# A change to a kernel

A Trainium2 kernel in Tile for eight cores. Each change is traced through the code before it is run; then its result is given, and at the end why.

## The inputs

From the reference program:

~~~python
D_MODEL = 1024
BATCH = 1
SEQ = 512
DEPTH = 1
N_MEM = 256
D_MIX = D_MODEL
POOL_WIDTH = D_MIX // 2
POOL_WINDOWS = (2, 4, 8, 16)
POOL_GROUPS = len(POOL_WINDOWS)
POOL_GROUP_DIM = POOL_WIDTH // POOL_GROUPS
SGU_WIDTH = D_MIX - POOL_WIDTH
SGU_HEADS = 4
SGU_HEAD_DIM = SGU_WIDTH // SGU_HEADS
CHUNK = 128
D_IN_PROJ = POOL_WIDTH + 2 * SGU_WIDTH
XATTN_HEADS = 4
XATTN_HEAD_DIM = D_MODEL // XATTN_HEADS
D_FF = 2816
CONV_WIDTH = 3
EPS = 1e-6
ATTN_HEADS = 8
HEAD_DIM = 64
ATTN_WIDTH = ATTN_HEADS * HEAD_DIM
CONV_WIDTH_2 = D_MODEL - ATTN_WIDTH
CONV_KERNEL = 31
FFN_KERNEL = 3
BLOCK_Q = 128
IN_WIDTH = 3 * ATTN_WIDTH + 2 * CONV_WIDTH_2
_drawn_inputs = setup_float32
def setup_float32(seed=0):
    out = dict(first_inputs(seed))
    for name, value in second_inputs(seed + 1).items():
        if name != "x":
            out[name + "_2"] = value
    return out
def setup_float32(seed=0):
    import zlib
    import numpy as np
    out = dict(_drawn_inputs(seed))
    spreads = {}
    factors = {'sgu_g': 3.735,
     'sgu_b': 2.856,
     'norm_xattn_g': 8.0,
     'mem_norm_g': 7.955,
     'conv_b': 4.377,
     'norm1_g_2': 5.606,
     'q_norm_g_2': 8.0,
     'k_norm_g_2': 8.0,
     'conv_dw_b_2': 8.0,
     'conv_ln_g_2': 24.484,
     'conv_ln_b_2': 47.431,
     'norm2_g_2': 5.4,
     'ffn_dw_b_2': 31.167,
     'norm_ffn_g': 3.893}
    for name, (base, spread) in spreads.items():
        noise = np.random.default_rng([zlib.crc32(name.encode()), seed]).standard_normal(out[name].shape)
        drawn = base * np.exp(spread * noise) if base else spread * noise
        out[name] = __import__('jax').numpy.asarray(drawn.astype(out[name].dtype))
    for name, factor in factors.items():
        out[name] = (out[name] * factor).astype(out[name].dtype)
    return out
def setup_inputs():
    return {k: jnp.asarray(v).astype(jnp.bfloat16) for k, v in setup_float32(0).items()}
~~~

## The kernel

This version passes the check below. Parts that the changes do not touch are left out, as marked.

~~~python
import numpy as np
import ml_dtypes
import concourse.bass as bass
from concourse import mybir
BF = mybir.dt.bfloat16
F16 = mybir.dt.float16
F32 = mybir.dt.float32
I32 = mybir.dt.int32
A = mybir.ActivationFunctionType
O = mybir.AluOpType
AX = mybir.AxisListType
G = [list(range(8))]
EPS = 1e-6
C8 = ("core_a", "core_b", "hbm")
def input_shard_spec():
    return {
        "wk": (None, None, C8),
        "wv": (None, None, C8),
        "w_down": (None, C8, None),
        "w_down_2": (None, C8, None),
    }
def _tables():
    core = np.zeros((8, 257), np.float32)
    for c in range(8):
        core[c, 0] = 0.0 if c == 0 else 1.0
        t = np.arange(64) + 64 * c
        for g, w in enumerate((2, 4, 8, 16)):
            core[c, 1 + 64 * g:65 + 64 * g] = 1.0 / np.minimum(t + 1, w)
    m = np.zeros((2, 64, 128), np.float32)
    m[:, :, :64] = np.tril(np.ones((64, 64)))[None]
    m[1, :, 64:] = 1.0
    ident = np.eye(128, dtype=np.float32)
    negtri = -np.tril(np.ones((128, 128), np.float32))
    b = lambda v: v.astype(ml_dtypes.bfloat16)
    return core, b(m), b(np.concatenate([ident, negtri], 1))
def kernel(tc, ins, outs):
    nc = tc.nc
    out = outs[0]
    PE, V, S, P, Q = nc.tensor, nc.vector, nc.scalar, nc.gpsimd, nc.sync
    t_core, t_mask, t_sq = _tables()
    d_core = nc.inline_tensor(t_core)
    d_mask = nc.inline_tensor(t_mask)
    d_sq = nc.inline_tensor(t_sq)
    with (
        tc.sbuf_pool(name="sb", bufs=1) as sb,
        tc.sbuf_pool(name="wk", bufs=2) as wk,
        tc.psum_pool(name="ps", bufs=8) as pp,
    ):
        r_kv = sb.tile([128, 8, 768], F16, name="r_kv")
        r_h = [sb.tile([128, 2048], F16, name=f"r_h{i}") for i in range(2)]
        r_rs = sb.tile([128, 8, 64], F32, name="r_rs")
        r_dn = [sb.tile([128, 8, 2, 64], F16, name=f"r_dn{i}") for i in range(4)]
        r_at = sb.tile([128, 8, 64], F16, name="r_at")
        allr = [r_kv, *r_h, r_rs, *r_dn, r_at]
        with tc.collective(replica_groups=G, shared_outs=[t[:] for t in allr], sems=26) as cc:
            sems = list(cc.sems)
            def gather(dst, src, pat=None):
                n = len(src.shape)
                f = " ".join("abcd"[: n - 1])
                pat = pat or f"R p {f} -> S p R {f}"
                sem = sems.pop()
                inc = cc.remote_dma_broadcast_einops(dst, src, remote_sem=sem, repeat=pat)
                cc.wait_inc(sem, inc, acquire=[dst])
            def alltoall(dst, src):
                n = len(src.shape)
                f = " ".join("abcd"[: n - 2])
                sem = sems.pop()
                inc = cc.remote_dma_broadcast_einops(
                    dst, src, remote_sem=sem, rearrange=f"R p S {f} -> S p R {f}")
                cc.wait_inc(sem, inc, acquire=[dst])
            _body(tc, nc, ins, out, sb, wk, pp, gather, alltoall, d_core, d_mask, d_sq,
                  r_kv, r_h, r_rs, r_dn, r_at)
def _body(tc, nc, ins, out, sb, wk, pp, gather, alltoall, d_core, d_mask, d_sq,
          r_kv, r_h, r_rs, r_dn, r_at):
    rh2 = [t[:].rearrange("p (k r t) -> p k r t", r=8, k=4) for t in r_h]
    r_o = [t[0:64, :].bitcast(BF).rearrange("p (r f) -> p r f", r=8) for t in r_h] + \
          [r_kv[0:64].rearrange("p r f -> p (r f)")[:, 2048 * i:2048 * i + 2048].bitcast(BF).rearrange("p (r f) -> p r f", r=8)
           for i in range(2)]
    PE, V, S, P, Q = nc.tensor, nc.vector, nc.scalar, nc.gpsimd, nc.sync
    def psum(shape, dt=F32):
        return pp.tile(shape, dt, name="bank", tag="bank")
    def mm(o, l, r, s, e, **k):
        PE.matmul(o, lhsT=l, rhs=r, start=s, stop=e, **k)
    p1cm = tc.sbuf_pool(name="p1", bufs=1)
    p1 = p1cm.__enter__()
# ... lines 86 to 89 left out
    w_in = [sb.tile([128, 8, 512], BF, name=f"w_in{i}") for i in range(3)]
    w_v, w_p, w_u = w_in
    def load_in(eng, i):
        c = (1024, 0, 512)[i]
        for h in range(2):
            eng.dma_start(out=w_in[i][:, 4 * h:4 * h + 4, :],
                          in_=ins["w_in"][0, 512 * h:512 * h + 512, c:c + 512].rearrange("(k p) f -> p k f", p=128))
    va = sb.tile([32, 128], BF, name="va")
    sqt = sb.tile([128, 256], BF, name="sqt")
    S.dma_start(out=sqt[:], in_=d_sq[:, :])
    for i, n in enumerate(["norm_mix_g", "mem_norm_g", "norm_xattn_g"]):
        S.dma_start(out=va[8 * i:8 * i + 8, :], in_=rows(ins[n][0]))
    S.dma_start(out=va[24:28, :], in_=rows(ins["sgu_g"][0]))
    S.dma_start(out=va[28:32, :], in_=rows(ins["pool_scale"][0]))
    load_in(S, 0)
    xa = p1.tile([128, 1024], BF, name="xa")
    xh = p1.tile([16, 1024], BF, name="xh")
# ... lines 107 to 110 left out
    load_in(S, 2)
    identb = sqt[:, 0:128]
    ppid = P.partition_id()
    ppar = ppid % 2
    core = p1.tile([128, 257], F32, name="core")
    P.dma_start(out=core[:], in_=d_core[bass.ds(ppid, 1), :].broadcast_to([128, 257]))
    swt = p1.tile([64, 4, 128], BF, name="swt")
    sw = ins["sgu_w"][0]
    P.dma_start(out=swt[:, :, 0:64], in_=sw[:, bass.ds(ppar * 64, 64), bass.ds(ppar * 64, 64)].rearrange("h t s -> t h s"))
    P.dma_start(out=swt[:, :, 64:128], in_=sw[:, bass.ds(ppar * 64, 64), bass.ds((1 - ppar) * 64, 64)].rearrange("h t s -> t h s"))
    mskt = p1.tile([64, 128], BF, name="mskt")
    P.dma_start(out=mskt[:], in_=d_mask[bass.ds(ppar, 1), :, :].rearrange("o t s -> (o t) s"))
    sgb = p1.tile([128, 4, 64], BF, name="sgb")
    P.dma_start(out=sgb[:], in_=ins["sgu_b"][0:1, :, bass.ds(ppar * 64, 64)].broadcast_to([128, 4, 64]))
    pw = p1.tile([128, 4, 128], BF, name="pw")
    P.dma_start(out=pw[:], in_=ins["pool_w"][0].rearrange("g c d -> c g d"))
    va1 = sb.tile([34, 128], BF, name="va1")
    V.memset(va1[:], 0.0)
    vb = sb.tile([33, 128], BF, name="vb")
    V.memset(vb[:], 0.0)
    cv = p1.tile([4, 3, 384], BF, name="cv")
# ... lines 132 to 148 left out
    ]
    def some(n):
        for _ in range(n):
            o, i = small.pop(0)
            Q.dma_start(out=o, in_=i)
    memt = p1.tile([128, 2, 1024], BF, name="memt")
    Q.dma_start(out=memt[:], in_=ins["mem"][0].rearrange("(b p) f -> p b f", p=128))
    w_k = p1.tile([128, 8, 128], BF, name="w_k")
    Q.dma_start(out=w_k[:], in_=ins["wk"][0].rearrange("(k p) f -> p k f", p=128))
    w_v2 = p1.tile([128, 8, 128], BF, name="w_v2")
    Q.dma_start(out=w_v2[:], in_=ins["wv"][0].rearrange("(k p) f -> p k f", p=128))
    some(2)
    def big(n, tag=None):
        w = sb.tile([128, 8, 1024], BF, name=n, tag=tag or n)
        for i in range(2):
            Q.dma_start(out=w[:, 4 * i:4 * i + 4, :],
                        in_=ins[n][0, 512 * i:512 * i + 512, :].rearrange("(k p) f -> p k f", p=128))
            some(3)
        return w
# ... lines 168 to 171 left out
    for i in range(2):
        w = sb.tile([128, 4, 1024], BF, name=f"wo{i}", tag=f"w_in{i}")
        Q.dma_start(out=w[:], in_=ins["wo"][0, 512 * i:512 * i + 512, :].rearrange("(k p) f -> p k f", p=128))
        w_o.append(w)
    def load_up(up, i):
        if i == 0:
            wt_ = sb.tile([128, 2, 8, 352], BF, name="wu0", tag="w_out")
            wu = [wt_[:, g] for g in range(2)]
        else:
            wu = [sb.tile([128, 8, 352], BF, name=f"wu{i}{g}", tag=f"w_in{g}") for g in range(2)]
            for t in wu:
                after_ag(t[0:1, 0, 0:1])
            wu = [t[:] for t in wu]
        for g in range(2):
            Q.dma_start(out=wu[g], in_=ins[up][0, :, bass.ds(pid * 352 + g * 2816, 352)].rearrange("(k p) f -> p k f", p=128))
        return wu
    def load_dn(dn, i):
        wd = sb.tile([128, 3, 1024], BF, name=f"wd{i}", tag=["w_in2", "wd1"][i])
        after_ag(wd[0:1, 0, 0:1])
        Q.dma_start(out=wd[:, 0:2, :], in_=ins[dn][0, 0:256, :].rearrange("(k p) f -> p k f", p=128))
        Q.dma_start(out=wd[0:96, 2, :], in_=ins[dn][0, 256:352, :])
        return wd
    def after_ag(ap):
        V.tensor_copy(ap, r_rs[0:1, 0, 0:1])
    wu1 = load_up("w_up", 0)
    identh = sb.tile([128, 128], F16, name="identh")
    identf = sb.tile([128, 128], F32, name="identf")
    V.tensor_copy(identh[:], identb)
    V.tensor_copy(identf[:], identb)
    ntri = sb.tile([128, 128], F16, name="ntri")
    nones = sb.tile([128, 128], F16, name="nones")
    V.tensor_copy(ntri[:], sqt[:, 128:256])
    V.memset(nones[:], -1.0)
    nident = sb.tile([128, 128], F16, name="nident")
    V.tensor_scalar(out=nident[:], in0=identb, scalar1=-1.0, scalar2=None, op0=O.mult)
    onesf = sb.tile([128, 128], F32, name="onesf")
    V.memset(onesf[:], 1.0)
    onesb = sb.tile([128, 128], BF, name="onesb")
    V.memset(onesb[:], 1.0)
    onesh = sb.tile([128, 128], F16, name="onesh")
    V.memset(onesh[:], 1.0)
    def mm_(o, l, r, s, e):
        return PE.matmul(o, lhsT=l, rhs=r, start=s, stop=e)
    def warm(n):
        t = psum([128, 512])
        for i in range(n):
            tc.keep_in_program_order(mm_(t[:], onesb[:], wz[:], True, True))
    wz = p1.tile([128, 512], BF, name="wz")
    V.memset(wz[:], 0.0)
    warm(9)
    pva = psum([128, 32], BF)
    PE.transpose(pva[:], va[:], identb[0:32, 0:32])
    ga = sb.tile([128, 32], F32, name="ga")
    V.tensor_copy(ga[:], pva[:])
    g_mix, g_mem, g_xa = (ga[:, 8 * i:8 * i + 8] for i in range(3))
    sgu_g, pscale = ga[:, 24:28], ga[:, 28:32]
    def rsqrt(dst, src, shape, scale, eps=EPS):
        n = shape[-1] if len(shape) == 2 else None
        m = wk.tile(shape, F32, name="rs_m")
        V.tensor_scalar(out=m[:], in0=src, scalar1=scale, scalar2=eps, op0=O.mult, op1=O.add)
        y = wk.tile(shape, F32, name="rs_y")
        ii = wk.tile(shape, I32, name="rs_i")
        V.tensor_scalar(out=ii[:], in0=m[:].bitcast(I32), scalar1=1, scalar2=None, op0=O.arith_shift_right)
        V.tensor_scalar(out=y[:].bitcast(I32), in0=ii[:], scalar1=-1.0, scalar2=float(0x5f3759df), op0=O.mult, op1=O.add)
        a = wk.tile(shape, F32, name="rs_a")
        for it in range(2):
            V.tensor_tensor(a[:], y[:], y[:], op=O.mult)
            V.scalar_tensor_tensor(out=a[:], in0=a[:], scalar=-0.5, in1=m[:], op0=O.mult, op1=O.mult)
            V.scalar_tensor_tensor(out=(dst if it == 1 else y[:]), in0=a[:], scalar=1.5, in1=y[:], op0=O.add, op1=O.mult)
    def bc(ap, n):
        return ap.unsqueeze(2).broadcast_to([ap.shape[0], ap.shape[1], n])
    def bcm(ap, k):
        return ap.unsqueeze(1).broadcast_to([ap.shape[0], k, ap.shape[1]])
    def pair(pool, name, n=64, dt=F32, tag=None):
        return [pool.tile([128, 4, n], dt, name=f"{name}{i}", tag=f"{tag or name}{i}") for i in range(2)]
    def table(func, after):
        t = wk.tile([1, 1], F32, name="tbl")
        S.activation(t[:], after[0:1, 0:1], func)
    def hsl(i):
        return slice(4 * i, 4 * i + 4)
    table(A.Gelu, onesf)
    junk = p1.tile([128, 1024], BF, name="junk")
    ssa = sb.tile([128, 2], F32, name="ssa")
    V.memset(ssa[:], 0.0)
    S.activation(junk[:], xa[:], A.Square, accum_out=ssa[:, 0:1])
    S.activation(junk[0:16, :], xh[:], A.Square, accum_out=ssa[0:16, 1:2])
    rsa = sb.tile([128, 2], F32, name="rsa")
    pxa = [psum([128, 4, 128], BF) for _ in range(2)]
    pxh = psum([128, 8, 16], BF)
    for k in range(8):
        PE.transpose(pxa[k // 4][:, k % 4, :], xa[:, 128 * k:128 * k + 128], identb)
    for k in range(8):
        PE.transpose(pxh[:, k, :], xh[:, 128 * k:128 * k + 128], identb[0:16, 0:16])
    warm(9)
    x32 = pair(p1, "x32", 144)
    xgh = pair(p1, "xgh", 144, F16)
    xgl = pair(p1, "xgl", 144, F16)
    for i in range(2):
        V.tensor_tensor(x32[i][:, :, 16:144], pxa[i][:], bc(g_mix[:, hsl(i)], 128), op=O.mult)
        V.tensor_tensor(x32[i][:, :, 0:16], pxh[:, hsl(i)], bc(g_mix[:, hsl(i)], 16), op=O.mult)
        S.copy(xgh[i][:], x32[i][:])
        V.tensor_tensor(xgl[i][:], x32[i][:], xgh[i][:], op=O.subtract)
    rsqrt(rsa[:], ssa[:], [128, 2], 1.0 / 1024)
    V.tensor_scalar(out=rsa[0:16, 1:2], in0=rsa[0:16, 1:2], scalar1=core[0:16, 0:1], scalar2=None, op0=O.mult)
    xT = pair(p1, "xT")
    for i in range(2):
        S.copy(xT[i][:], pxa[i][:, :, 0:64])
    XA = [(xgh[0], k) for k in range(4)] + [(xgl[0], k) for k in range(4)] + \
         [(xgh[1], 4 + k) for k in range(4)] + [(xgl[1], 4 + k) for k in range(4)]
# ... lines 281 to 283 left out
    vg = p1.tile([128, 512], F32, name="vg")
    S.activation(vg[:], pv[:], A.Gelu, scale=rsa[:, 0:1])
    st = sb.tile([128, 6], F32, name="st")
    V.bn_stats(st[:], vg[:])
    mv = sb.tile([128, 2], F32, name="mv")
    V.bn_aggr(mv[:], st[:])
    rv = sb.tile([128, 1], F32, name="rv")
    rsqrt(rv[:], mv[:, 1:2], [128, 1], 1.0)
    nmv = sb.tile([128, 1], F32, name="nmv")
    V.scalar_tensor_tensor(out=nmv[:], in0=mv[:, 0:1], scalar=-1.0, in1=rv[:], op0=O.mult, op1=O.mult)
    vh = p1.tile([128, 512], F16, name="vh")
    vl = p1.tile([128, 512], F16, name="vl")
    S.activation(vh[:], vg[:], A.Identity, scale=rv[:, 0:1], bias=nmv[:, 0:1])
    V.tensor_scalar(out=vg[:], in0=vg[:], scalar1=rv[:, 0:1], scalar2=nmv[:, 0:1], op0=O.mult, op1=O.add)
    V.tensor_tensor(vl[:], vg[:], vh[:], op=O.subtract)
    dg = p1.tile([128, 80], F32, name="dg")
    V.tensor_scalar(out=dg[0:64, 16:80], in0=identf[0:64, 0:64], scalar1=rsa[0:64, 0:1], scalar2=None, op0=O.mult)
    V.tensor_scalar(out=dg[0:16, 0:16], in0=identf[0:16, 0:16], scalar1=rsa[0:16, 1:2], scalar2=None, op0=O.mult)
# ... lines 302 to 304 left out
    rb = p1.tile([128, 80], F32, name="rb")
# ... lines 306 to 310 left out
    swT = p1.tile([128, 4, 64], BF, name="swT")
# ... lines 312 to 320 left out
    wk32 = p1.tile([128, 8, 128], F32, name="wk32")
    wkh = p1.tile([128, 8, 128], F16, name="wkh")
    wkl = p1.tile([128, 8, 128], F16, name="wkl")
    wvg = p1.tile([128, 8, 128], F16, name="wvg")
# ... lines 325 to 328 left out
    ssm = sb.tile([128, 2], F32, name="ssm")
    for b in range(2):
        tc.keep_in_program_order(S.activation(junk[:], memt[:, b, :], A.Square, accum_out=ssm[:, b:b + 1]))
    rsm = sb.tile([128, 2], F32, name="rsm")
# ... lines 333 to 339 left out
    p32 = p1.tile([128, 4, 80], F32, name="p32")
    V.tensor_tensor(p32[:], ppp[:], bcm(rb[:], 4), op=O.mult)
    s2 = p1.tile([128, 4, 80], F32, name="s2")
    s4 = p1.tile([128, 4, 80], F32, name="s4")
    s8 = p1.tile([128, 4, 80], F32, name="s8")
# ... lines 345 to 347 left out
    d32 = p1.tile([128, 4, 64], F32, name="d32")
# ... lines 349 to 355 left out
    dh = p1.tile([128, 4, 64], F16, name="dh")
    dl = p1.tile([128, 4, 64], F16, name="dl")
    S.copy(dh[:], d32[:])
    V.tensor_tensor(dl[:], d32[:], dh[:], op=O.subtract)
    u32 = p1.tile([128, 4, 64], F32, name="u32")
# ... lines 361 to 364 left out
    dgm = p1.tile([128, 2, 128], F32, name="dgm")
    prm = psum([128, 2, 128])
    for b in range(2):
        V.tensor_scalar(out=dgm[:, b], in0=identf[:], scalar1=rsm[:, b:b + 1], scalar2=None, op0=O.mult)
        mm(prm[:, b], onesf[:], dgm[:, b], True, True)
    rmb = p1.tile([128, 256], F32, name="rmb")
    V.tensor_copy(rmb[:], prm[:].rearrange("p b t -> p (b t)"))
    s_kv = p1.tile([128, 768], F16, name="s_kv")
# ... lines 373 to 388 left out
    z32 = p1.tile([128, 4, 64], F32, name="z32")
# ... lines 390 to 393 left out
    yl = pair(p1, "yl", 64, F16)
    def split(hi, lo, src):
        S.copy(hi[:], src[:])
        V.tensor_tensor(lo[:], src[:], hi[:], op=O.subtract)
# ... lines 398 to 400 left out
    split(yh[1], yl[1], y32[1])
    def wsel(w, k):
        return w[k // 4][:, k % 4, :] if isinstance(w, list) else w[:, k, :]
    def proj(w, *acts):
        ps = [psum([128, 4, 64]) for _ in range(2)]
        for kh in range(2):
            for m in range(8):
                for ai, act in enumerate(acts):
                    for k in range(4):
                        mm(ps[m // 4][:, m % 4, :], wsel(w, 4 * kh + k)[:, 128 * m:128 * m + 128], act[kh][:, k, :],
                           kh == 0 and m % 4 == 0 and ai == 0 and k == 0, kh == 1 and ai == len(acts) - 1 and k == 3,
                           skip_group_check=True)
        return ps
    def sumsq(h32, pool_, name):
        q = pair(wk, "sq", 64, BF)
        ps = psum([128, 64])
        for i in range(2):
            S.activation(q[i][:], h32[i][:], A.Square)
            for k in range(4):
                mm(ps[:], onesb[:], q[i][:, k, :], i == 0 and k == 0, i == 1 and k == 3)
        return ps
    k32 = p1.tile([128, 256], F32, name="k32")
    V.tensor_tensor(k32[:], pk[:], rmb[:], op=O.mult)
    S.copy(s_kv[:, 0:256], k32[:])
    V.tensor_tensor(s_kv[:, 256:512], k32[:], s_kv[:, 0:256], op=O.subtract)
    gather(r_kv[:], s_kv[:])
    ph = proj(w_out, yh, yl)
    h1 = pair(p1, "h1")
    t32 = pair(p1, "t32", tag="x32")
    ah = pair(p1, "ah", 64, F16)
    al = pair(p1, "al", 64, F16)
    for i in range(2):
        V.tensor_tensor(h1[i][:], ph[i][:], xT[i][:], op=O.add)
        V.tensor_tensor(t32[i][:], h1[i][:], bc(g_xa[:, hsl(i)], 64), op=O.mult)
        split(ah[i], al[i], t32[i])
    pva1 = psum([128, 34], BF)
    PE.transpose(pva1[:], va1[:], identb[0:34, 0:34])
    ga1 = sb.tile([128, 34], F32, name="ga1")
    V.tensor_copy(ga1[:], pva1[:])
    g_ffn, g_fin, g_n1, g_n2 = (ga1[:, 8 * i:8 * i + 8] for i in range(4))
    gq, gk = ga1[0:64, 32:33], ga1[0:64, 33:34]
    pvb = psum([128, 34], BF)
    PE.transpose(pvb[:, 0:33], vb[:], identb[0:33, 0:33])
    gb = sb.tile([128, 33], F32, name="gb")
    V.tensor_copy(gb[:], pvb[:, 0:33])
    W = (128, 128, 96)
    pcv = psum([128, 9, 4], BF)
    for g in range(3):
        for j in range(3):
            PE.transpose(pcv[:, 3 * g + j, :], cv[:, g, 128 * j:128 * j + 128], identb[0:4, 0:4])
    gc = sb.tile([128, 9, 4], F32, name="gc")
    V.tensor_copy(gc[:], pcv[:])
    pss = sumsq(h1, p1, "h1")
    pq = proj(w_q, ah, al)
    rq = p1.tile([128, 64], F32, name="rq")
    rsqrt(rq[:], pss[:], [128, 64], 1.0 / 1024)
    q32 = pair(p1, "q32")
    qh = pair(p1, "qh", 64, F16)
    ql = pair(p1, "ql", 64, F16)
    for i in range(2):
        V.scalar_tensor_tensor(out=q32[i][:], in0=pq[i][:], scalar=1.0 / 16, in1=bcm(rq[:], 4), op0=O.mult, op1=O.mult)
        split(qh[i], ql[i], q32[i])
    nmx = sb.tile([128, 2], F32, name="nmx")
    sme = sb.tile([128, 2], F32, name="sme")
    rse = sb.tile([128, 2], F32, name="rse")
    e16 = [p1.tile([128, 256], F16, name=f"e16{i}") for i in range(2)]
    prT = [p1.tile([128, 2, 128], F16, name=f"prT{i}") for i in range(2)]
    oh = pair(p1, "oh", 64, F16)
    pscs = [psum([128, 256]) for _ in range(2)]
    for hp in range(2):
        for hh in range(2):
# ... lines 472 to 474 left out
            for d in range(2):
                kt = 2 * h + d
                for qa, ko in ((qh, 0), (qh, 256), (ql, 0)):
                    mm(o_, qa[hp][:, kt % 4, :], r_kv[:, kt, ko:ko + 256], n == 0, n == 5)
                    n += 1
    for hp in range(2):
        c = slice(hp, hp + 1)
        V.tensor_reduce(nmx[:, c], pscs[hp][:], axis=AX.X, op=O.max, negate=True)
        S.activation(e16[hp][:], pscs[hp][:], A.Exp, bias=nmx[:, c], accum_out=sme[:, c])
    for hp in range(2):
        c = slice(hp, hp + 1)
        V.reciprocal(rse[:, c], sme[:, c])
        V.tensor_scalar(out=e16[hp][:], in0=e16[hp][:], scalar1=rse[:, c], scalar2=None, op0=O.mult)
# ... lines 488 to 506 left out
    p2cm = tc.sbuf_pool(name="p2", bufs=1, reuse_waits="tile")
    p2 = p2cm.__enter__()
    def send_h(i, h32, g):
        for hf in range(2):
            s = p2.tile([128, 4, 64], F16, name=f"s_h{i}{hf}")
            V.tensor_tensor(s[:], h32[hf][:], bc(g[:, hsl(hf)], 64), op=O.mult)
            gather(rh2[hf], s[:], "R p k t -> S p k R t")
        ps = sumsq(h32, p2, f"x{i}")
        s_rs = p2.tile([128, 64], F32, name=f"s_rs{i}")
        rsqrt(s_rs[:], ps[:], [128, 64], 1.0 / 1024)
        gather(r_rs[:], s_rs[:])
    hs = [p2.tile([128, 514], F16, name=f"hs{i}") for i in range(4)]
    for t in hs:
        P.memset(t[:, 0:2], 0.0)
    def ffn(i, wu, wd, first, done):
# ... lines 522 to 524 left out
        for j in range(3):
# ... lines 526 to 533 left out
            for g in range(2 if first else 1):
                h_ = hs[(2 * j + g) % 4]
                V.tensor_tensor(h_[0:w, 2:514], pu_[g][0:w, :], rbc[0:w], op=O.mult)
                ps = psum([128, 512])
                for k in range(3):
                    mm(ps[0:w, :], dgc[0:w, ((g if first else 2) * 3 + j) * 3 + k, 0:w], h_[0:w, k:k + 512], k == 0, k == 2)
                pc.append(ps)
            sg = wk.tile([128, 512], F16, name="sg")
            a_ = p2.tile([128, 512], F16, name=f"act{j}")
            S.activation(sg[0:w], pc[0][0:w, :], A.Silu, bias=gc[0:w, (0 if first else 6) + j, 3:4])
            if first:
                V.scalar_tensor_tensor(out=a_[0:w], in0=pc[1][0:w, :], scalar=gc[0:w, 3 + j, 3:4], in1=sg[0:w],
                                       op0=O.add, op1=O.mult)
            else:
                gr = wk.tile([128, 512], F32, name="gr")
                V.tensor_tensor(gr[0:w], sg[0:w], rbc[0:w], op=O.mult)
                V.tensor_tensor(a_[0:w], pu_[1][0:w, :], gr[0:w], op=O.mult)
            act.append(a_)
        for pc_ in range(4):
            sd = p2.tile([128, 8, 2, 64], F16, name=f"s_dn{pc_}")
            for m in range(2):
                mt = 2 * pc_ + m
                ps = psum([128, 8, 64])
                for j in range(3):
                    w = W[j]
                    mm(ps[:], wd[0:w, j, 128 * mt:128 * mt + 128], act[j][0:w], j == 0, j == 2)
                if m % 2:
                    V.tensor_copy(sd[:, :, m, :], ps[:])
                else:
                    S.copy(sd[:, :, m, :], ps[:])
            alltoall(r_dn[pc_][:], sd[:])
        for pc_ in range(4):
            done(pc_, r_dn[pc_])
    send_h(0, h2, g_ffn)
    dgc = sb.tile([128, 27, 128], BF, name="dgc")
    for g in range(3):
        for j in range(3):
            w = W[j]
            for k in range(3):
                V.tensor_scalar(out=dgc[0:w, (g * 3 + j) * 3 + k, 0:w], in0=sqt[0:w, 0:w],
                                scalar1=gc[0:w, 3 * g + j, k:k + 1], scalar2=None, op0=O.mult)
    wd1 = load_dn("w_down", 0)
    w_i2 = sb.tile([128, 8, 5, 64], BF, name="w_i2")
    after_ag(w_i2[0:1, 0, 0, 0:1])
    for g in range(5):
        Q.dma_start(out=w_i2[:, :, g, :], in_=ins["w_in_2"][0, :, bass.ds(pid * 64 + g * 512, 64)].rearrange("(k p) f -> p k f", p=128))
    w_o2 = sb.tile([128, 8, 1024], BF, name="w_o2", tag="wq")
    after_ag(w_o2[0:1, 0, 0:1])
    Q.dma_start(out=w_o2[0:64], in_=ins["w_out_2"][0, 0:512, :].rearrange("(k p) f -> p k f", p=64))
    Q.dma_start(out=w_o2[64:128], in_=ins["w_out_2"][0, 512:1024, :].rearrange("(k p) f -> p k f", p=64))
    wu2 = load_up("w_up_2", 1)
    id2 = sb.tile([128, 64], BF, name="id2")
    V.tensor_tensor(id2[:], sqt[:, 0:64], sqt[:, 64:128], op=O.add)
    dgd = sb.tile([128, 16, 64], BF, name="dgd")
    for j in range(16):
        (V, P)[j % 2].tensor_scalar(out=dgd[:, j, :], in0=id2[:], scalar1=gb[:, j:j + 1], scalar2=None, op0=O.mult)
    wd2 = load_dn("w_down_2", 1)
    res = [psum([128, 4, 64]) for _ in range(2)]
    def reduce1(pc_, rd):
        for r in range(8):
            mm(res[pc_ // 2][:, 2 * (pc_ % 2):2 * (pc_ % 2) + 2, :], identh[:], rd[:, r], r == 0, r == 7, skip_group_check=True)
    ffn(0, wu1, wd1, True, reduce1)
    h3 = pair(p2, "h3")
    gg = sb.tile([128, 8], F32, name="gg")
# ... lines 598 to 601 left out
    for i in range(2):
        V.tensor_tensor(h3[i][:], res[i][:], h2[i][:], op=O.add)
        s = p2.tile([128, 4, 64], F16, name=f"s_h1{i}")
        V.tensor_tensor(s[:], h3[i][:], bc(gg[:, hsl(i)], 64), op=O.mult)
        gather(rh2[i], s[:], "R p k t -> S p k R t")
    for i in range(2):
        V.tensor_tensor(hg[i][:], h3[i][:], bc(g_fin[:, hsl(i)], 64), op=O.mult)
        for j, t in enumerate((h3, hg)):
            for d in range(2):
                S.activation(q2[j][i][:, :, 64 * d:64 * d + 64], t[i][:], A.Square)
            for k in range(4):
                mm(pcl[:, j:j + 1], q2[j][i][:, k, :], onesb[:, 0:1], i == 0 and j == 0 and k == 0, i == 1 and k == 3,
                   skip_group_check=True)
    am = p2.tile([128, 1], F32, name="am")
    V.tensor_scalar(out=am[:], in0=pcl[:, 0:1], scalar1=1.0 / 1024, scalar2=EPS, op0=O.mult, op1=O.add)
    V.tensor_scalar(out=am[:], in0=am[:], scalar1=EPS * 1024, scalar2=None, op0=O.mult)
    V.tensor_tensor(am[:], am[:], pcl[:, 1:2], op=O.add)
    s_rs = p2.tile([128, 64], F32, name="s_rs1")
    V.memset(s_rs[:], 0.0)
    rsqrt(s_rs[:, 0:1], am[:], [128, 1], 1.0 / 1024, 0.0)
    gather(r_rs[:], s_rs[:])
    pf = sumsq(h3, p2, "h3")
    rf = p2.tile([128, 64], F32, name="rf")
    rsqrt(rf[:], pf[:], [128, 64], 1.0 / 1024)
    x2 = pair(p2, "x2")
    for i in range(2):
        V.tensor_tensor(x2[i][:], hg[i][:], bcm(rf[:], 4), op=O.mult)
    rcol = p2.tile([128, 4], F32, name="rcol")
    V.tensor_copy(rcol[0:64, :], r_rs[0:64, 0::2, 0])
    V.tensor_copy(rcol[64:128, :], r_rs[64:128, 1::2, 0])
    qk = p2.tile([128, 4, 2, 64], F32, name="qk")
    vt = p2.tile([128, 4, 64], F16, name="vt")
    sgm = p2.tile([128, 4, 64], F32, name="sgm")
    cc2 = p2.tile([128, 4, 2, 64], F16, name="cc2")
    for b in range(4):
        ps = psum([128, 5, 64])
        for k in range(8):
            mm(ps[:], r_h[k // 4][:, 512 * (k % 4) + 128 * b:512 * (k % 4) + 128 * b + 128], w_i2[:, k], k == 0, k == 7)
        S.activation(sgm[:, b], ps[:, 4, :], A.Sigmoid, scale=rcol[:, b:b + 1])
        V.tensor_scalar(out=qk[:, b], in0=ps[:, 0:2, :], scalar1=rcol[:, b:b + 1], scalar2=None, op0=O.mult)
        V.tensor_scalar(out=vt[:, b], in0=ps[:, 2, :], scalar1=rcol[:, b:b + 1], scalar2=None, op0=O.mult)
        V.scalar_tensor_tensor(out=cc2[:, b, 0], in0=ps[:, 3, :], scalar=rcol[:, b:b + 1], in1=sgm[:, b], op0=O.mult, op1=O.mult)
        P.tensor_copy(cc2[:, b, 1], cc2[:, b, 0])
    sqk = p2.tile([128, 8, 64], F32, name="sqk")
    qk8 = qk[:].rearrange("p b t d -> p (b t) d")
    V.tensor_tensor(sqk[:], qk8, qk8, op=O.mult)
    ssq = p2.tile([128, 8], F32, name="ssq")
    V.tensor_reduce(ssq[:], sqk[:], axis=AX.X, op=O.add)
    rqk = p2.tile([128, 8], F32, name="rqk")
    rsqrt(rqk[:], ssq[:], [128, 8], 1.0 / 64)
    qkn = p2.tile([128, 8, 64], F16, name="qkn")
    V.tensor_tensor(qkn[:], qk8, bc(rqk[:], 64), op=O.mult)
    pqt = psum([64, 2, 4, 128], F16)
    for b in range(4):
        for t in range(2):
            PE.transpose(pqt[:, t, b, :], qkn[:, 2 * b + t, :], identh[:])
    qT = p2.tile([64, 512], F16, name="qT")
    kT = p2.tile([64, 512], F16, name="kT")
    V.tensor_scalar(out=qT[:], in0=pqt[:, 0].rearrange("p b t -> p (b t)"), scalar1=gq, scalar2=0.125, op0=O.mult, op1=O.mult)
    S.activation(kT[:], pqt[:, 1].rearrange("p b t -> p (b t)"), A.Copy, scale=gk)
    pct = psum([128, 4, 128], F16)
    for b in range(4):
        PE.transpose(pct[:, b, :], cc2[:, b].rearrange("p a d -> p (a d)"), identh[:])
    cpad = p2.tile([128, 544], F16, name="cpad")
    P.memset(cpad[:, 0:30], 0.0)
    P.memset(cpad[:, 540:544], 0.0)
    S.copy(cpad[0:64, 30:542], pct[0:64].rearrange("p b t -> p (b t)"))
    V.tensor_copy(cpad[64:128, 29:541], pct[64:128].rearrange("p b t -> p (b t)"))
    s_at = p2.tile([128, 8, 64], F16, name="s_at")
    pzs, sps, sls = [], [], []
    for j in range(4):
        n = 512 - 128 * j
        ps = psum([128, 512])
        mm(ps[:, 0:n], kT[:, 128 * j:128 * j + 128], qT[:, 128 * j:512], True, False, skip_group_check=True)
        sp = p2.tile([128, 512], F16, name=f"sp{j}")
        sf = wk.tile([128, 512], F32, name="sf")
        S.activation(sf[:, 0:n], ps[:, 0:n], A.Softplus)
        if n > 128:
            V.tensor_copy(sp[:, 128:n], sf[:, 128:n])
        P.affine_select(out=sp[:, 0:128], in_=sf[:, 0:128], pattern=[[1, 128]], base=0, channel_multiplier=-1,
                        compare_op=O.is_gt, fill=0.0)
        sl = p2.tile([128, 512], F16, name=f"sl{j}")
        V.tensor_tensor(sl[:, 0:n], sf[:, 0:n], sp[:, 0:n], op=O.subtract)
        pzs.append(ps)
        sps.append(sp)
        sls.append(sl)
    pat = psum([128, 512])
    wts = []
    for j in range(4):
        n = 512 - 128 * j
        mm(pzs[j][:, 0:n], ntri[:], sps[j][:, 0:n], False, False, skip_group_check=True)
        mm(pzs[j][:, 0:n], nident[:], sls[j][:, 0:n], False, j == 3, skip_group_check=True)
        for j2 in range(j + 1, 4):
            n2 = 512 - 128 * j2
            mm(pzs[j][:, 128 * (j2 - j):n], nones[:], sps[j2][:, 0:n2], False, j2 == 3, skip_group_check=True)
        wt = p2.tile([128, 512], F16, name=f"wt{j}")
        V.tensor_scalar(out=pzs[j][:, 0:128], in0=pzs[j][:, 0:128], scalar1=0.0, scalar2=None, op0=O.min)
        S.activation(wt[:, 0:n], pzs[j][:, 0:n], A.Exp)
        P.affine_select(out=wt[:, 0:128], in_=wt[:, 0:128], pattern=[[1, 128]], base=0, channel_multiplier=-1,
                        compare_op=O.is_gt, fill=0.0)
        wts.append(wt)
    for j in range(4):
        n = 512 - 128 * j
        mm(pat[0:64, 128 * j:512], vt[:, j, :], wts[j][:, 0:n], j == 0, j == 3, skip_group_check=True)
    S.copy(s_at[0:64], pat[0:64].rearrange("p (s t) -> p s t", s=8))
    pcv = psum([128, 512])
    for j in range(16):
        mm(pcv[64:128, :], dgd[:, j, :], cpad[:, 2 * j:2 * j + 512], j == 0, j == 15)
    S.activation(s_at[64:128], pcv[64:128].rearrange("p (s t) -> p s t", s=8), A.Identity, bias=gb[64:128, 16:17])
    alltoall(r_at[:], s_at[:])
    hi = slice(64, 128)
    pmn = psum([128, 64])
    for r in range(8):
        mm(pmn[hi, :], onesh[hi, 0:64], r_at[hi, r, :], r == 0, r == 7)
    mean = p2.tile([128, 64], F32, name="mean")
    V.tensor_scalar(out=mean[hi], in0=pmn[hi], scalar1=1.0 / 512, scalar2=None, op0=O.mult)
    xc = p2.tile([128, 8, 64], F32, name="xc")
    V.tensor_tensor(xc[hi], r_at[hi], bcm(mean[hi], 8), op=O.subtract)
    xq = p2.tile([128, 8, 64], BF, name="xq")
    S.activation(xq[hi], xc[hi], A.Square)
    pvr = psum([128, 64])
    for r in range(8):
        mm(pvr[hi, :], onesb[hi, 0:64], xq[hi, r, :], r == 0, r == 7)
    rl = p2.tile([128, 64], F32, name="rl")
    m_ = p2.tile([128, 64], F32, name="m_")
    V.memset(m_[0:64], 1.0)
    V.tensor_copy(m_[hi], pvr[hi])
    rsqrt(rl[:], m_[:], [128, 64], 1.0 / 512)
    V.tensor_tensor(xc[hi], xc[hi], bcm(rl[hi], 8), op=O.mult)
    for r in range(8):
        S.activation(r_at[hi, r, :], xc[hi, r, :], A.Silu, scale=gb[hi, 17 + r:18 + r], bias=gb[hi, 25 + r:26 + r])
    px = proj(w_o2, [r_at[:, hsl(i)] for i in range(2)])
    x3 = pair(p2, "x3")
    x3h = pair(p2, "x3h", 64, F16)
    for i in range(2):
        V.tensor_tensor(x3[i][:], px[i][:], x2[i][:], op=O.add)
        P.tensor_copy(x3h[i][:], x3[i][:])
    send_h(2, x3, g_n2)
    def finish(pc_, rd):
        pt = psum([64, 2, 128])
        for m in range(2):
            mt = 2 * pc_ + m
            for r in range(8):
                mm(pt[:, m, :], rd[:, r, m, :], identh[:], r == 0, False)
            mm(pt[:, m, :], x3h[mt // 4][:, mt % 4, :], identh[:], False, True)
        s_o = p2.tile([64, 256], BF, name=f"s_o{pc_}")
        V.tensor_copy(s_o[:], pt[:].rearrange("p m f -> p (m f)"))
        gather(r_o[pc_], s_o[:])
        (Q, S)[pc_ % 2].dma_start(out=out[0, :, 256 * pc_:256 * pc_ + 256].rearrange("(r p) f -> p r f", p=64), in_=r_o[pc_])
    ffn(2, wu2, wd2, False, finish)
    p2cm.__exit__(None, None, None)
~~~

## The check

Each version is built for the chip and then run in the instruction-level simulator with its race detector on. The run must end, and the outputs must be finite and agree with the reference within bounds. A version can fail by a data race, a semaphore race, a deadlock, NaN or inf, wrong values, a read of memory that it has not written, or a refusal by the build. The simulator fills memory that was never written with NaN and refuses most reads of bytes that still belong to an earlier tile. Tile gives a tile its slot at its first write; tiles of one tag take their slots in the order in which the code first writes them, while other ready work may be reordered; a deadlock over slots is found when the kernel is built.

## Change 1, to the kernel above

~~~diff
--- before.py
+++ after.py
@@ -50,9 +50,10 @@
         r_h = [sb.tile([128, 2048], F16, name=f"r_h{i}") for i in range(2)]
         r_rs = sb.tile([128, 8, 64], F32, name="r_rs")
         r_dn = [sb.tile([128, 8, 2, 64], F16, name=f"r_dn{i}") for i in range(4)]
-        r_at = sb.tile([128, 8, 64], F16, name="r_at")
-        allr = [r_kv, *r_h, r_rs, *r_dn, r_at]
-        with tc.collective(replica_groups=G, shared_outs=[t[:] for t in allr], sems=26) as cc:
+        r_at = sb.tile([64, 8, 64], F16, name="r_at")
+        r_cv = sb.tile([128, 8, 64], F16, name="r_cv")
+        allr = [r_kv, *r_h, r_rs, *r_dn, r_at, r_cv]
+        with tc.collective(replica_groups=G, shared_outs=[t[64:128] if t is r_cv else t[:] for t in allr], sems=26) as cc:
             sems = list(cc.sems)
             def gather(dst, src, pat=None):
                 n = len(src.shape)
@@ -69,9 +70,9 @@
                     dst, src, remote_sem=sem, rearrange=f"R p S {f} -> S p R {f}")
                 cc.wait_inc(sem, inc, acquire=[dst])
             _body(tc, nc, ins, out, sb, wk, pp, gather, alltoall, d_core, d_mask, d_sq,
-                  r_kv, r_h, r_rs, r_dn, r_at)
+                  r_kv, r_h, r_rs, r_dn, r_at, r_cv)
 def _body(tc, nc, ins, out, sb, wk, pp, gather, alltoall, d_core, d_mask, d_sq,
-          r_kv, r_h, r_rs, r_dn, r_at):
+          r_kv, r_h, r_rs, r_dn, r_at, r_cv):
     rh2 = [t[:].rearrange("p (k r t) -> p k r t", r=8, k=4) for t in r_h]
     r_o = [t[0:64, :].bitcast(BF).rearrange("p (r f) -> p r f", r=8) for t in r_h] + \
           [r_kv[0:64].rearrange("p r f -> p (r f)")[:, 2048 * i:2048 * i + 2048].bitcast(BF).rearrange("p (r f) -> p r f", r=8)
@@ -245,8 +246,8 @@
     def pair(pool, name, n=64, dt=F32, tag=None):
         return [pool.tile([128, 4, n], dt, name=f"{name}{i}", tag=f"{tag or name}{i}") for i in range(2)]
     def table(func, after):
-        t = wk.tile([1, 1], F32, name="tbl")
-        S.activation(t[:], after[0:1, 0:1], func)
+        t = wk.tile([128, 1], F32, name="tbl")
+        S.activation(t[0:after.shape[0]], after[:, 0:1], func, scale=0.0)
     def hsl(i):
         return slice(4 * i, 4 * i + 4)
     table(A.Gelu, onesf)
@@ -438,11 +439,15 @@
     ga1 = sb.tile([128, 34], F32, name="ga1")
     V.tensor_copy(ga1[:], pva1[:])
     g_ffn, g_fin, g_n1, g_n2 = (ga1[:, 8 * i:8 * i + 8] for i in range(4))
-    gq, gk = ga1[0:64, 32:33], ga1[0:64, 33:34]
+    gqk = sb.tile([64, 1], F32, name="gqk")
+    V.tensor_tensor(gqk[:], ga1[0:64, 32:33], ga1[0:64, 33:34], op=O.mult)
+    gqk = gqk[:, 0:1]
     pvb = psum([128, 34], BF)
     PE.transpose(pvb[:, 0:33], vb[:], identb[0:33, 0:33])
     gb = sb.tile([128, 33], F32, name="gb")
     V.tensor_copy(gb[:], pvb[:, 0:33])
+    lnh = sb.tile([128, 16], F32, name="lnh")
+    V.tensor_scalar(out=lnh[:], in0=gb[:, 17:33], scalar1=0.5, scalar2=None, op0=O.mult)
     W = (128, 128, 96)
     pcv = psum([128, 9, 4], BF)
     for g in range(3):
@@ -570,8 +575,9 @@
         for j in range(3):
             w = W[j]
             for k in range(3):
-                V.tensor_scalar(out=dgc[0:w, (g * 3 + j) * 3 + k, 0:w], in0=sqt[0:w, 0:w],
-                                scalar1=gc[0:w, 3 * g + j, k:k + 1], scalar2=None, op0=O.mult)
+                tc.keep_in_program_order((V, V, P)[j].tensor_scalar(
+                    out=dgc[0:w, (g * 3 + j) * 3 + k, 0:w], in0=sqt[0:w, 0:w],
+                    scalar1=gc[0:w, 3 * g + j, k:k + 1], scalar2=None, op0=O.mult))
     wd1 = load_dn("w_down", 0)
     w_i2 = sb.tile([128, 8, 5, 64], BF, name="w_i2")
     after_ag(w_i2[0:1, 0, 0, 0:1])
@@ -586,7 +592,7 @@
     V.tensor_tensor(id2[:], sqt[:, 0:64], sqt[:, 64:128], op=O.add)
     dgd = sb.tile([128, 16, 64], BF, name="dgd")
     for j in range(16):
-        (V, P)[j % 2].tensor_scalar(out=dgd[:, j, :], in0=id2[:], scalar1=gb[:, j:j + 1], scalar2=None, op0=O.mult)
+        tc.keep_in_program_order(P.tensor_scalar(out=dgd[:, j, :], in0=id2[:], scalar1=gb[:, j:j + 1], scalar2=None, op0=O.mult))
     wd2 = load_dn("w_down_2", 1)
     res = [psum([128, 4, 64]) for _ in range(2)]
     def reduce1(pc_, rd):
@@ -618,6 +624,7 @@
     V.tensor_tensor(am[:], am[:], pcl[:, 1:2], op=O.add)
     s_rs = p2.tile([128, 64], F32, name="s_rs1")
     V.memset(s_rs[:], 0.0)
+    V.tensor_scalar(out=s_rs[:, 1:2], in0=am[:], scalar1=1.0 / 1024, scalar2=None, op0=O.mult)
     rsqrt(s_rs[:, 0:1], am[:], [128, 1], 1.0 / 1024, 0.0)
     gather(r_rs[:], s_rs[:])
     pf = sumsq(h3, p2, "h3")
@@ -626,65 +633,91 @@
     x2 = pair(p2, "x2")
     for i in range(2):
         V.tensor_tensor(x2[i][:], hg[i][:], bcm(rf[:], 4), op=O.mult)
-    rcol = p2.tile([128, 4], F32, name="rcol")
-    V.tensor_copy(rcol[0:64, :], r_rs[0:64, 0::2, 0])
-    V.tensor_copy(rcol[64:128, :], r_rs[64:128, 1::2, 0])
-    qk = p2.tile([128, 4, 2, 64], F32, name="qk")
+    rcol = p2.tile([128, 2, 4], F32, name="rcol")
+    for j in range(2):
+        for d in range(2):
+            V.tensor_copy(rcol[64 * d:64 * d + 64, j, :], r_rs[64 * d:64 * d + 64, d::2, j])
+    rhalf = p2.tile([128, 4], F32, name="rhalf")
+    V.tensor_scalar(out=rhalf[:], in0=rcol[:, 0, :], scalar1=0.5, scalar2=None, op0=O.mult)
+    def in2(g0, n):
+        ps = [psum([128, 2, n, 64]) for _ in range(2)]
+        for kh in range(2):
+            for b in range(4):
+                for k in range(4):
+                    mm(ps[b // 2][:, b % 2], r_h[kh][:, 512 * k + 128 * b:512 * k + 128 * b + 128],
+                       w_i2[:, 4 * kh + k, g0:g0 + n], kh == 0 and b % 2 == 0 and k == 0, kh == 1 and k == 3,
+                       skip_group_check=True)
+        return ps
+    pqk = in2(0, 2)
+    pvab = in2(2, 3)
+    sqk = [p2.tile([128, 4, 64], F32, name=f"sqk{i}") for i in range(2)]
+    ssq = p2.tile([128, 8], F32, name="ssq")
+    for i in range(2):
+        S.activation(sqk[i][:], pqk[i][:].rearrange("p b t d -> p (b t) d"), A.Square)
+        V.tensor_reduce(ssq[:, 4 * i:4 * i + 4], sqk[i][:], axis=AX.X, op=O.add)
+    ssm2 = p2.tile([128, 4, 2], F32, name="ssm2")
+    V.scalar_tensor_tensor(out=ssm2[:], in0=bc(rcol[:, 1, :], 2), scalar=64.0 * EPS,
+                           in1=ssq[:].rearrange("p (b t) -> p b t", t=2), op0=O.mult, op1=O.add)
+    rqk = p2.tile([128, 8], F32, name="rqk")
+    rsqrt(rqk[:], ssm2[:].rearrange("p b t -> p (b t)"), [128, 8], 1.0 / 64, 0.0)
+    qkn = [p2.tile([128, 4, 64], F16, name=f"qkn{i}") for i in range(2)]
+    for i in range(2):
+        V.tensor_tensor(qkn[i][:], pqk[i][:].rearrange("p b t d -> p (b t) d"), bc(rqk[:, 4 * i:4 * i + 4], 64), op=O.mult)
     vt = p2.tile([128, 4, 64], F16, name="vt")
-    sgm = p2.tile([128, 4, 64], F32, name="sgm")
-    cc2 = p2.tile([128, 4, 2, 64], F16, name="cc2")
-    for b in range(4):
-        ps = psum([128, 5, 64])
-        for k in range(8):
-            mm(ps[:], r_h[k // 4][:, 512 * (k % 4) + 128 * b:512 * (k % 4) + 128 * b + 128], w_i2[:, k], k == 0, k == 7)
-        S.activation(sgm[:, b], ps[:, 4, :], A.Sigmoid, scale=rcol[:, b:b + 1])
-        V.tensor_scalar(out=qk[:, b], in0=ps[:, 0:2, :], scalar1=rcol[:, b:b + 1], scalar2=None, op0=O.mult)
-        V.tensor_scalar(out=vt[:, b], in0=ps[:, 2, :], scalar1=rcol[:, b:b + 1], scalar2=None, op0=O.mult)
-        V.scalar_tensor_tensor(out=cc2[:, b, 0], in0=ps[:, 3, :], scalar=rcol[:, b:b + 1], in1=sgm[:, b], op0=O.mult, op1=O.mult)
-        P.tensor_copy(cc2[:, b, 1], cc2[:, b, 0])
-    sqk = p2.tile([128, 8, 64], F32, name="sqk")
-    qk8 = qk[:].rearrange("p b t d -> p (b t) d")
-    V.tensor_tensor(sqk[:], qk8, qk8, op=O.mult)
-    ssq = p2.tile([128, 8], F32, name="ssq")
-    V.tensor_reduce(ssq[:], sqk[:], axis=AX.X, op=O.add)
-    rqk = p2.tile([128, 8], F32, name="rqk")
-    rsqrt(rqk[:], ssq[:], [128, 8], 1.0 / 64)
-    qkn = p2.tile([128, 8, 64], F16, name="qkn")
-    V.tensor_tensor(qkn[:], qk8, bc(rqk[:], 64), op=O.mult)
-    pqt = psum([64, 2, 4, 128], F16)
+    th = [p2.tile([128, 2, 64], F32, name=f"th{i}") for i in range(2)]
+    cg = [p2.tile([128, 2, 64], F16, name=f"cg{i}") for i in range(2)]
+    for i in range(2):
+        for b in range(2):
+            S.activation(th[i][:, b], pvab[i][:, b, 2, :], A.Tanh, scale=rhalf[:, 2 * i + b:2 * i + b + 1])
+        V.scalar_tensor_tensor(out=th[i][:], in0=th[i][:], scalar=1.0, in1=pvab[i][:, :, 1, :], op0=O.add, op1=O.mult)
+        V.tensor_tensor(cg[i][:], th[i][:], bc(rhalf[:, 2 * i:2 * i + 2], 64), op=O.mult)
+    table(A.Softplus, th[1][:, 1])
+    for i in range(2):
+        V.tensor_tensor(vt[:, 2 * i:2 * i + 2], pvab[i][:, :, 0, :], bc(rcol[:, 0, 2 * i:2 * i + 2], 64), op=O.mult)
+    qT = p2.tile([64, 512], F16, name="qT")
+    kT = p2.tile([64, 512], F16, name="kT")
+    pqt = [psum([64, 4, 128], F16) for _ in range(2)]
     for b in range(4):
         for t in range(2):
-            PE.transpose(pqt[:, t, b, :], qkn[:, 2 * b + t, :], identh[:])
-    qT = p2.tile([64, 512], F16, name="qT")
-    kT = p2.tile([64, 512], F16, name="kT")
-    V.tensor_scalar(out=qT[:], in0=pqt[:, 0].rearrange("p b t -> p (b t)"), scalar1=gq, scalar2=0.125, op0=O.mult, op1=O.mult)
-    S.activation(kT[:], pqt[:, 1].rearrange("p b t -> p (b t)"), A.Copy, scale=gk)
+            PE.transpose(pqt[t][:, b, :], qkn[b // 2][:, 2 * (b % 2) + t, :], identh[:])
+    S.copy(kT[:], pqt[1][:].rearrange("p b t -> p (b t)"))
+    V.tensor_scalar(out=qT[:], in0=pqt[0][:].rearrange("p b t -> p (b t)"), scalar1=gqk, scalar2=0.125, op0=O.mult, op1=O.mult)
+    pzs, sps, sls = [], [], []
+    for j in range(4):
+        n = 512 - 128 * j
+        ps = psum([128, 512])
+        mm(ps[:, 0:n], kT[:, 128 * j:128 * j + 128], qT[:, 128 * j:512], True, False, skip_group_check=True)
+        pzs.append(ps)
     pct = psum([128, 4, 128], F16)
     for b in range(4):
-        PE.transpose(pct[:, b, :], cc2[:, b].rearrange("p a d -> p (a d)"), identh[:])
+        for d in range(2):
+            PE.transpose(pct[64 * d:64 * d + 64, b, :], cg[b // 2][:, b % 2, :], identh[:])
     cpad = p2.tile([128, 544], F16, name="cpad")
     P.memset(cpad[:, 0:30], 0.0)
     P.memset(cpad[:, 540:544], 0.0)
     S.copy(cpad[0:64, 30:542], pct[0:64].rearrange("p b t -> p (b t)"))
     V.tensor_copy(cpad[64:128, 29:541], pct[64:128].rearrange("p b t -> p (b t)"))
-    s_at = p2.tile([128, 8, 64], F16, name="s_at")
-    pzs, sps, sls = [], [], []
     for j in range(4):
         n = 512 - 128 * j
-        ps = psum([128, 512])
-        mm(ps[:, 0:n], kT[:, 128 * j:128 * j + 128], qT[:, 128 * j:512], True, False, skip_group_check=True)
         sp = p2.tile([128, 512], F16, name=f"sp{j}")
-        sf = wk.tile([128, 512], F32, name="sf")
-        S.activation(sf[:, 0:n], ps[:, 0:n], A.Softplus)
+        sf = p2.tile([128, 512], F32, name=f"sf{j}")
+        S.activation(sf[:, 0:n], pzs[j][:, 0:n], A.Softplus)
         if n > 128:
             V.tensor_copy(sp[:, 128:n], sf[:, 128:n])
         P.affine_select(out=sp[:, 0:128], in_=sf[:, 0:128], pattern=[[1, 128]], base=0, channel_multiplier=-1,
                         compare_op=O.is_gt, fill=0.0)
         sl = p2.tile([128, 512], F16, name=f"sl{j}")
         V.tensor_tensor(sl[:, 0:n], sf[:, 0:n], sp[:, 0:n], op=O.subtract)
-        pzs.append(ps)
         sps.append(sp)
         sls.append(sl)
+    table(A.Exp, sf[:])
+    pcv = psum([128, 512])
+    for j in range(16):
+        mm(pcv[64:128, :], dgd[:, j, :], cpad[:, 2 * j:2 * j + 512], j == 0, j == 15)
+    hi = slice(64, 128)
+    s_cv = p2.tile([128, 8, 64], F16, name="s_cv")
+    S.activation(s_cv[hi], pcv[hi].rearrange("p (s t) -> p s t", s=8), A.Identity, bias=gb[hi, 16:17])
+    alltoall(r_cv[hi], s_cv[hi])
     pat = psum([128, 512])
     wts = []
     for j in range(4):
@@ -703,20 +736,16 @@
     for j in range(4):
         n = 512 - 128 * j
         mm(pat[0:64, 128 * j:512], vt[:, j, :], wts[j][:, 0:n], j == 0, j == 3, skip_group_check=True)
-    S.copy(s_at[0:64], pat[0:64].rearrange("p (s t) -> p s t", s=8))
-    pcv = psum([128, 512])
-    for j in range(16):
-        mm(pcv[64:128, :], dgd[:, j, :], cpad[:, 2 * j:2 * j + 512], j == 0, j == 15)
-    S.activation(s_at[64:128], pcv[64:128].rearrange("p (s t) -> p s t", s=8), A.Identity, bias=gb[64:128, 16:17])
-    alltoall(r_at[:], s_at[:])
-    hi = slice(64, 128)
+    s_at = p2.tile([64, 8, 64], F16, name="s_at")
+    S.copy(s_at[:], pat[0:64].rearrange("p (s t) -> p s t", s=8))
+    alltoall(r_at[0:64], s_at[:])
     pmn = psum([128, 64])
     for r in range(8):
-        mm(pmn[hi, :], onesh[hi, 0:64], r_at[hi, r, :], r == 0, r == 7)
+        mm(pmn[hi, :], onesh[hi, 0:64], r_cv[hi, r, :], r == 0, r == 7)
     mean = p2.tile([128, 64], F32, name="mean")
     V.tensor_scalar(out=mean[hi], in0=pmn[hi], scalar1=1.0 / 512, scalar2=None, op0=O.mult)
     xc = p2.tile([128, 8, 64], F32, name="xc")
-    V.tensor_tensor(xc[hi], r_at[hi], bcm(mean[hi], 8), op=O.subtract)
+    V.tensor_tensor(xc[hi], r_cv[hi], bcm(mean[hi], 8), op=O.subtract)
     xq = p2.tile([128, 8, 64], BF, name="xq")
     S.activation(xq[hi], xc[hi], A.Square)
     pvr = psum([128, 64])
@@ -728,9 +757,19 @@
     V.tensor_copy(m_[hi], pvr[hi])
     rsqrt(rl[:], m_[:], [128, 64], 1.0 / 512)
     V.tensor_tensor(xc[hi], xc[hi], bcm(rl[hi], 8), op=O.mult)
-    for r in range(8):
-        S.activation(r_at[hi, r, :], xc[hi, r, :], A.Silu, scale=gb[hi, 17 + r:18 + r], bias=gb[hi, 25 + r:26 + r])
-    px = proj(w_o2, [r_at[:, hsl(i)] for i in range(2)])
+    V.tensor_tensor(xc[hi], xc[hi], bc(lnh[hi, 0:8], 64), op=O.mult)
+    V.tensor_tensor(xc[hi], xc[hi], bc(lnh[hi, 8:16], 64), op=O.add)
+    tl = p2.tile([128, 8, 64], F32, name="tl")
+    S.activation(tl[hi], xc[hi], A.Tanh)
+    cvn = p2.tile([128, 8, 64], F16, name="cvn")
+    V.scalar_tensor_tensor(out=cvn[hi], in0=tl[hi], scalar=1.0, in1=xc[hi], op0=O.add, op1=O.mult)
+    table(A.Silu, tl[hi, 0])
+    px = [psum([128, 4, 64]) for _ in range(2)]
+    for pl, src in ((hi, cvn), (slice(0, 64), r_at)):
+        for m in range(8):
+            for r in range(8):
+                mm(px[m // 4][:, m % 4, :], w_o2[pl, r, 128 * m:128 * m + 128], src[pl, r, :],
+                   src is cvn and m % 4 == 0 and r == 0, src is r_at and r == 7, skip_group_check=True)
     x3 = pair(p2, "x3")
     x3h = pair(p2, "x3h", 64, F16)
     for i in range(2):
~~~

### Trace

1. Hunks in order.
   - `r_at` becomes `[64, 8, 64]`. `r_cv` is new at `[128, 8, 64]`, with its upper 64 partitions shared. `_body` takes `r_cv`.
   - `table` reads all partitions of `after` with `scale=0.0`.
   - `gqk` replaces `gq`/`gk`; `lnh` is half of `gb[:, 17:33]`.
   - `dgc` is split over V and P, `dgd` moves to P, both kept in program order.
   - `s_rs[:, 1:2]` carries `am/1024`.
   - `in2` fills four PSUM tiles (`pqk`, `pvab`). The q/k norm acts on raw values, the gate uses Tanh, `pqt` becomes two banks, and `pzs` moves earlier.
   - `pct` is written by partition halves. `sf{j}` moves to `p2`. `s_cv` is sent by its own alltoall.
   - LayerNorm output goes through Tanh into `cvn`. `px` is accumulated from partitions 64:128, then 0:64.

2. Semaphores. Are 26 enough? Each call does `sems.pop()`. Printed calls: `r_kv` 1, `send_h(0)` 3, `ffn` 4, middle sends 3, `r_cv` 1, `r_at` 1, `send_h(2)` 3, `ffn` 4, `finish` 4. That is 24, one more than before. Each transfer owns its semaphore, so no wait can be met by another's increment.

3. `alltoall(r_cv[hi], s_cv[hi])`: source and destination are both `[64, 8, 64]`, so `n` is 3 and the pattern has one free letter. Source bytes come from `S.activation(s_cv[hi], ...)`. The readers `pmn` and `xc` use only `r_cv[hi]`, which `acquire=[dst]` covers. Partitions 0:64 of `r_cv` are never read. `r_at[0:64]` fills the whole smaller tile. The old local Silu write into `r_at` is gone, so no local write meets the remote one.

4. `table`. Does the wider read touch unwritten bytes? `onesf` is memset whole. `th[1][:, 1]` is `[128, 64]` and complete. `sf[:]` is `sf3`, whose column 0 lies inside its n = 128. `tl[hi, 0]` is `[64, 64]`, written by Tanh; the output is `t[0:64]`. Input at partition 64 and output at 0 are both quadrant starts. Calls in left-out lines, if any, cannot be judged.

5. Norm algebra. `am/1024` is the argument of the rsqrt in column 0, so column 1 holds 1/r². The old norm used r·raw with mean plus EPS. Dividing by r² gives mean(raw²) + EPS·`am/1024`. `64.0 * EPS` times column 1 plus `ssq`, scaled by 1/64 with eps 0.0, gives exactly that. `rcol[64*d:..., j, :]` reads cores d, d+2, d+4, d+6, so entry b is token block b as before. Both columns are written before the gather.

6. `in2` by hand. For n = 3 a tile is 2·3·64·4 = 1536 bytes, within one bank. For b = 0, k = 0 start is set and clears the bank's bits. For b = 1, k = 0 it is not set, and its columns overwrite since their bits are clear. At kh = 1 all add, and the last is k = 3. b = 2 starts the second tile. No later start in the bank destroys a partial sum. The PSUM page's idiom of `first_mm` on the first matmul only, with disjoint columns, is met.

7. Indices. `ssq` slot 4i + 2(b%2) + t equals 2b + t, and `rqk` is used in the same order by `qkn[i]`. In `pvab`, group 0 is v, 1 the value, 2 the gate. (1 + tanh(0.5·r·gate))·value·0.5·r equals the old sigmoid product. Every V instruction here has at most one PSUM tensor input. `gqk` multiplies q by both gains, which leaves each q·k product unchanged.

8. `pct`. Transposing `cg` (`[128, 64]`) gives `[64, 128]` at partition 0 or 64, F16 into F16. The two halves are different column tiles and neither accumulates. `cpad` takes the same two copies of the data as the old duplicated `cc2`.

9. PSUM slots. Can eight banks lock up? Order: `pqk` 2, `pvab` 2, `pqt` 2, `pzs` 4, `pct`, `pcv`, `pat`, `pmn`, `pvr`, `px` 2. `pzs[2]` and `pzs[3]` can reuse the `pqk` slots, freed by `qkn`. `pct` and `pcv` can take the `pvab` slots, whose readers need only `rhalf`/`rcol`. `pat` and `pmn` can take the `pqt` slots, freed by `qT`/`kT`. While the four `pzs` live, `pct`, `pcv` and `pat` make seven. Every releasing reader depends only on earlier tiles, so no cycle forms.

10. Kept order. The `dgc` and `dgd` edges follow code order. `dgd` needs `id2` and `gb`, both written earlier on V. P reads SBUF only, and pointer scalars on P were already used for `dgd`. The forward edges add no cycle.

11. LayerNorm tail. `lnh[hi, 0:8]` and `[8:16]` broadcast to `[64, 8, 64]` and give y/2 in `xc`; (tanh(y/2) + 1)·y/2 is silu(y). All operands start at partition 64. The LayerNorm affine terms are columns 17:25 and 25:33, as in the old Silu.

12. `px`. The first pass uses rows 64:128 and the second rows 0:64, into the same banks. m = 0 and m = 4 with `cvn` set start; the other m find clear bits and overwrite. The second pass adds, ending at `r == 7`. Weights `w_o2[64:128]` hold rows 512:1024, matching `cvn`. The sums are right.

13. Do two row tiles collide in a bank? The Trainium skill's PSUM page says matmuls of different row tiles must not access one bank at once. The last `cvn` matmuls (m = 4 to 7) write `px[1]`, while the first `r_at` matmuls (m = 0 to 3) write `px[0]`. `px[1]` gets its first `r_at` write 32 matmuls after its last `cvn` write, and `px[0]` is likewise 32 apart. The TensorE page says matmuls start and complete in program order, so the same bank is not accessed at once in this order. Only queue order separates them, which a stricter checker could refuse.

14. Cross-core reuse. `send_h(2)` overwrites `r_h` and `r_rs` remotely. It needs `px`, hence `r_cv` and `r_at` from every core. Those sends follow the v, gate, q and k results, hence all reads of `r_h` and `rcol`.

15. Space. `sf` adds 8 KiB to `p2` and frees 4 in `wk`; `tl`, `cvn`, `s_cv`, `r_cv`, `th` and `cg` are partly offset by the removed `qk`, `sgm` and `cc2`. Growth is about 6 to 7 KiB, and the total cannot be formed from the printed lines.

16. Weighing. No certain fault is found. The riskiest new access is the accumulation of `px` from two row tiles, closed by the m-outer order `for m in range(8)` that keeps passes on one bank 32 matmuls apart. Next comes the half-shared `r_cv`, closed by `alltoall(r_cv[hi], s_cv[hi])`. The forecast is a pass, with a bank conflict on `px` as the main alternative.

Verdict before the run: it passes the check (chance of passing: 71 in 100).

### Result

The version failed with a data race.

~~~text
concourse.bass_interp.WorkerRaceCondition: Worker process crashed during simulation: 1 (exit code 1), 2 (exit code 1), 3 (exit code 1), 4 (exit code 1), 7 (exit code 1), 8 (exit code 1)
Worker 1 raised bass_rust.PsumBankConflict: PSUM bank conflict (core 0): PE WRITE(bank_1825) and the earlier PE WRITE(bank_1825) both use PSUM bank 2, partitions 0-31, and nothing orders them: the earlier instruction is PE instruction #1904 and engine PE is only synchronized with PE instructions through #1840. PSUM collision: two Tensor Engine matmuls from different row tiles (stationary operands at SBUF partitions 64 and 0, tiling mode 64x128) write the same PSUM bank quadrant (partitions 0-127 and 0-127) without ordering. The PE array runs different row tiles of one tiling mode concurrently; [cut]
Prior Instruction I-1858 :  PE Matmult out=[dt.float32@bank_1825_set+192:[[256, 128], [1, 64]]] in=[dt.float16@cvn_1821_set+33216:[[512, 64], [1, 64]], dt.bfloat16@w_o2_1216_set+531840:[[8192, 64], [1, 128]]] start_tensor_calc=False stop_tensor_calc=False tile_size=(64, 128) tile_position=(64, 0) ldweights=False  layer=timed_kernel
Current Instruction I-1891 :  PE Matmult wait:S[DMAHOSTGEN1_88]>=64 out=[dt.float32@bank_1825_set:[[256, 128], [1, 64]]] in=[dt.float16@r_at_114_set:[[512, 64], [1, 64]], dt.bfloat16@w_o2_1216_set:[[8192, 64], [1, 128]]] start_tensor_calc=False stop_tensor_calc=False tile_size=(64, 128) tile_position=(0, 0) ldweights=False  layer=timed_kernel
Prior Instruction Traceback:
File "kernel.py", line 72, in kernel
_body(tc, nc, ins, out, sb, wk, pp, gather, alltoall, d_core, d_mask, d_sq,
File "kernel.py", line 771, in _body
mm(px[m // 4][:, m % 4, :], w_o2[pl, r, 128 * m:128 * m + 128], src[pl, r, :],
File "kernel.py", line 84, in mm
PE.matmul(o, lhsT=l, 
~~~

## Trying a fix

Step 13 names this pair of accesses but wrongly lets queue order separate them. Earlier I-1858 (PE #1904) has row tile (64, 0); its offset 192 is m = 3 and its `cvn` column 448 is r = 7, the last `cvn` write to `px[0]`. Current I-1891, row tile (0, 0), is the first `r_at` write to that bank, m = 0, r = 0. Its wait is for the `r_at` transfer; PE is synchronized only through #1840. The message is cut after its concurrency sentence. `for pl, src in ...` set this off; the old `proj` contracted all 128 partitions. `px[1]` has the same slip. A repair must give each row tile its own banks and sum afterwards. Merging the halves into one operand would lose the early `cvn` pass.

~~~diff
--- before.py
+++ after.py
@@ -765,14 +765,15 @@
     V.scalar_tensor_tensor(out=cvn[hi], in0=tl[hi], scalar=1.0, in1=xc[hi], op0=O.add, op1=O.mult)
     table(A.Silu, tl[hi, 0])
-    px = [psum([128, 4, 64]) for _ in range(2)]
-    for pl, src in ((hi, cvn), (slice(0, 64), r_at)):
+    pxs = [[psum([128, 4, 64]) for _ in range(2)] for _ in range(2)]
+    for px, pl, src in ((pxs[0], hi, cvn), (pxs[1], slice(0, 64), r_at)):
         for m in range(8):
             for r in range(8):
                 mm(px[m // 4][:, m % 4, :], w_o2[pl, r, 128 * m:128 * m + 128], src[pl, r, :],
-                   src is cvn and m % 4 == 0 and r == 0, src is r_at and r == 7, skip_group_check=True)
+                   m % 4 == 0 and r == 0, r == 7, skip_group_check=True)
     x3 = pair(p2, "x3")
     x3h = pair(p2, "x3h", 64, F16)
     for i in range(2):
-        V.tensor_tensor(x3[i][:], px[i][:], x2[i][:], op=O.add)
+        V.tensor_tensor(x3[i][:], pxs[0][i][:], x2[i][:], op=O.add)
+        V.tensor_tensor(x3[i][:], pxs[1][i][:], x3[i][:], op=O.add)
         P.tensor_copy(x3h[i][:], x3[i][:])
     send_h(2, x3, g_n2)
~~~

Four live tiles hold four different banks, each written from one row tile, and a reused slot waits for its Vector reader. Each add takes one PSUM input, and each bank clears its bits at m = 0 or m = 4. SBUF use does not grow. Four banks fit among eight, since `pmn` and `pvr` are released by earlier readers. The main remaining risk is a second fault after `px` that the stopped run never reached. Chance of passing: 85 in 100.

The patched version passed the check.

The run confirms that the two passes conflicted and that separate banks end the conflict; the patched version was not run on a chip. The patch cures the fault and adds no wait between the passes. It keeps the early `cvn` pass and gives up two more banks and one Vector add per half. That the wait of I-1891 is for the `r_at` transfer is an inference: the message ties its semaphore to no buffer. No other printed place needs mending. Separate banks are not the only possible repair, as the try said: a wait that holds the second pass on a bank until the first pass's matmuls there have completed would order the two as well.

## Why change 1 failed

The deciding rule comes from the PSUM page: different row tiles may not access one bank at once, and software must order them. Queue order is not that. Before the change `proj` contracted all 128 partitions in each matmul, so one row tile wrote each bank.

The PSUM page measured such collisions on trn2 as error 1004 or wrong sums, so the hazard is real there; whether these two matmuls, with others issued between them, would overlap was not run.

The trace in hindsight. Step 13 found the exact place and closed it wrongly: "the same bank is not accessed at once in this order". It took program-order completion and a distance of 32 matmuls as ordering. Its count is right, since the 32 matmuls of the other bank lie between the last `cvn` write of a bank and its first `r_at` write, but no count of matmuls is a wait. Nothing in the failing loop makes the second pass wait for the first pass's matmuls; `cc.wait_inc` makes readers of `r_at` wait only for data sent by the cores.

Tile gives two TensorE accesses to one bank of one tile queue order only, which is not enough across row tiles of one tiling mode. Step 13's closing words about a stricter checker already gave the finding.

Step 16 repeated the error by calling the m-outer order a closure. Step 12's arithmetic holds, but it settles the sums only.

To carry over. When a change splits a contraction into matmuls whose stationary operands start at different partitions, check whether different row tiles write the same bank and 32-partition quadrant. If they do, and the matmuls are of one tiling mode, give each row tile its own PSUM tile, or make the later write wait for the earlier one to complete; issue order and distance on the PE queue do not count.
